# A change to a kernel

A Trainium2 kernel in raw Bass. Each change is traced through the code before it is run; then its result is given, and at the end why.

## The inputs

From the reference program:

~~~python
D_MODEL = 1024
BATCH = 1
SEQ = 512
DEPTH = 2
N_META = 16
BLOCK = 128
A_HEADS = 8
A_HEAD_DIM = 64
IDX_HEADS = 8
IDX_DIM = 64
TOPK_MAX = 256
N_BUCKETS = 32
MAX_DISTANCE = 128
B_HEADS = 4
B_QK_DIM = 128
B_V_DIM = 256
ROPE_BASE = 10000.0
C_HEADS = 16
C_HEAD_DIM = 64
D_FF = 2816
CONV_WIDTH = 3
EPS = 1e-6
A_Q = A_HEADS * A_HEAD_DIM
A_IQ = IDX_HEADS * IDX_DIM
B_QK = B_HEADS * B_QK_DIM
B_V = B_HEADS * B_V_DIM
EVEN_SPLITS = [A_Q, A_Q, A_Q, A_IQ, IDX_DIM, IDX_HEADS, B_QK, B_QK, B_V, B_V]
EVEN_IN = sum(EVEN_SPLITS)
EVEN_OUT = A_Q + B_V
C_W = C_HEADS * C_HEAD_DIM
ODD_IN = 3 * C_W
DEPTH_2 = 1
HEAD_DIM = 64
FOX_HEADS = 4
FOX_W = FOX_HEADS * HEAD_DIM
CONV_W = 256
CONV_K = 3
MLSTM_HEADS = 4
MLSTM_W = MLSTM_HEADS * HEAD_DIM
MLSTM_CHUNK = 64
SWA_Q_HEADS = 8
SWA_KV_HEADS = 2
SWA_W = SWA_Q_HEADS * HEAD_DIM
SWA_KV_W = SWA_KV_HEADS * HEAD_DIM
WINDOW = 128
Q_BLOCK = 128
REL_BUCKETS = 32
REL_MAX_DIST = 128
N_BRANCH = 4
IN_COLS = sum(SPLIT_SIZES)
def setup_inputs(seed=0):
    out = dict(first_inputs(seed))
    for name, value in second_inputs(seed + 1).items():
        if name != "x":
            out[name + "_2"] = value
    return out
def setup_inputs(seed=0):
    import zlib
    import numpy as np
    out = dict(_drawn_inputs(seed))
    spreads = {}
    factors = {'ffn_conv_b': 5.952,
     'fox_q_gain_2': 6.751,
     'fox_k_gain_2': 8.0,
     'mlstm_i_bias_2': 200.0,
     'mlstm_h_gain_2': 3.963,
     'swa_q_gain_2': 8.0,
     'swa_k_gain_2': 8.0,
     'swa_sinks_2': 171.665,
     'rel_bias_2': 2.968}
    for name, (base, spread) in spreads.items():
        noise = np.random.default_rng([zlib.crc32(name.encode()), seed]).standard_normal(out[name].shape)
        drawn = base * np.exp(spread * noise) if base else spread * noise
        out[name] = __import__('jax').numpy.asarray(drawn.astype(out[name].dtype))
    for name, factor in factors.items():
        out[name] = (out[name] * factor).astype(out[name].dtype)
    return out
~~~

## The kernel

This version passes the check below. Parts that the changes do not touch are left out, as marked.

~~~python
from contextlib import ExitStack, contextmanager
import numpy as np
import concourse.bass as bass
from concourse import mybir
F32 = mybir.dt.float32
F32R = mybir.dt.float32r
ALU = mybir.AluOpType
ACT = mybir.ActivationFunctionType
AX_X = mybir.AxisListType.X
P = 128
D = 1024
KB = D // P
# ... lines 13 to 45 left out
        self.sem, self.made, self.read = sem, Count(), {}
# ... lines 47 to 55 left out
class Stage:
    def __init__(self, name, first, units, trips=1):
        self.name, self.first, self.units, self.trips = name, first, units, trips
        self.advance = units // 4 if trips > 1 else 0
        assert trips == 1 or units % 4 == 0
        self.end = first + units * trips
def make_plan():
# ... lines 63 to 69 left out
    add("b_v0", 4), add("b_q0", 2), add("b_k0", 2), add("b_g0", 4)
    add("b_q1", 2), add("b_k1", 2), add("b_v1", 4)
# ... lines 72 to 89 left out
PLAN = make_plan()
# ... lines 91 to 119 left out
def program(nc, xT, w_all, params, consts, extra, sinks, relb1, relb2, scratch, out):
    ctx = ExitStack()
    with ctx:
# ... lines 123 to 128 left out
        ps = ctx.enter_context(nc.psum_tensor("ps", [P, 8, 512], F32))
# ... lines 130 to 193 left out
        sig = {n: signal(n) for n in (
# ... lines 195 to 197 left out
            "idx_dup_read", "p_scores", "p_lo", "p_logits", "p_exp", "p_scaled", "p_turned", "p_copied", "p_av",
# ... lines 199 to 219 left out
        def unit(stage, b, i=0):
            u = stage.first + b
# ... lines 222 to 230 left out
        def pe_first(pe, units, T, before=None, both=False):
            js, ns = unit(*units[3])
            xh, xl = normed(T)
            for group in [(k, units[:3]) for k in range(KB)] + [(k, units[3:]) for k in range(KB)]:
# ... lines 235 to 237 left out
                for stage, b in group[1]:
                    j, n = unit(stage, b)
                    if k == 0:
# ... lines 241 to 243 left out
                        elif stage.first + b >= 4:
# ... lines 245 to 251 left out
                if k == 1 and len(group[1]) == 3 and before is not None:
                    tables_product(pe, dsa_views()["tables"])
                if k == NORM_AT and len(group[1]) == 3:
                    if before is not None:
                        before.take(pe, "pe")
# ... lines 257 to 260 left out
        def three_products(pe, bank, j, k, x, blk, first, last, T=T1):
            for part, (w, x_) in enumerate(((wh, x[0]), (wh, x[1]), (wl, x[0]))):
                for h, (c0, c1) in enumerate(halves(T)):
                    mm = pe.matmul(ps[:, bank + h, 0:c1 - c0], w[:, j, k, :], moving(x_, blk, c0, c1),
                                   start=(first and part == 0), stop=(last and part == 2))
            return mm
        def woven_group(pe, u, k, bank, before, x=None, last=KB - 1, T=T1):
            j, n = u % 4, u // 4 + 1
            if k == 0:
                pe.wait_ge(split_ready[j], n)
                pe.wait_ge(acc_free[before % 4], before // 4 + 1)
            mm = three_products(pe, bank, j, k, x if x else normed(T), k, k == 0, k == last, T)
            if k == last:
                mm.then_inc(unit_done[j], 1)
        def woven_evac(v, u, bank, dst, scale=1.0):
# ... lines 276 to 286 left out
        def pe_units(pe, stage, T, src=None, blocks=tuple(range(KB)), groups=None, only=None, start=0, ready=None):
            sh, sl = src if src else normed(T)
            def body(i):
                for b in (range(stage.units) if only is None else only):
                    j, n = unit(stage, b, i)
                    pe.wait_ge(split_ready[j], n)
                    if stage.first + b >= 4:
# ... lines 294 to 340 left out
        def evac_act(act, stage, T, dst, func, only=None):
# ... lines 342 to 358 left out
        def norm_views(T, both=False):
# ... lines 360 to 376 left out
        def norm_act(act, stage, T, off, gain, first, then=None, both=False):
# ... lines 378 to 401 left out
            j, _ = unit(*first)
# ... lines 403 to 414 left out
        def norm_dve(v, stage, T, off, gain, first, both=False):
# ... lines 416 to 436 left out
            j, _ = unit(*first)
# ... lines 438 to 537 left out
        def ffn_pe(pe, l):
            T, TU = FFN_T[l]
            pe_first(pe, [(PLAN[f"ffn{l}_up0"], b) for b in range(4)], T)
            for c, (m0, n) in enumerate(CHUNKS):
                pe_units(pe, PLAN[f"ffn{l}_up{c}"], T, start=(c == 0))
                before = y_ready.reader("pe").value()
                pe_units(pe, PLAN[f"ffn{l}_down{c}"], TU, (YBLK[TU](Yh), YBLK[TU](Yl)), tuple(range(n)), ready=before)
                y_ready.take(pe, "pe", n)
        def turn_pe(pe, jobs, between=None, base=6, first=0):
            for n, (parts, _) in enumerate(jobs, first):
# ... lines 548 to 576 left out
        def turn_copy(eng, who, jobs, scale=1.0, between=None, base=6, first=0, centred=None):
            c = turn_count.setdefault(who, [0, 0])
            for n, (_, copies) in enumerate(jobs, first):
# ... lines 580 to 583 left out
                if centred is not None and who == "act":
                    eng.wait_ge(turn_done[q].sem, c[q])
                    turn_out[q].by(centred_copy(eng, centred, jobs[n - first], q, base))
# ... lines 587 to 643 left out
        S_BANK, F_BANK, T_BANK, O_AT, M_AT_BANK = 0, 4, 2, 6, 7
# ... lines 645 to 655 left out
        def pairs_pe(pe, cases, p, done=0, fill=None):
            N = len(cases)
            for n in range(N + 2):
                if fill:
                    fill(n, 0)
                if n < N:
                    c = cases[n]
                    if n:
                        pe.wait_ge(sig["p_logits"].sem, done + n)
# ... lines 665 to 689 left out
        def pairs_act(act, cases, p, done=0, fill=None):
            N = len(cases)
            for n in range(N + 2):
                if fill:
                    fill(n, 0)
                if n < N:
                    c, a = cases[n], n % 2
                    R, K = c["R"], c["K"]
                    act.wait_ge(sig["p_logits"].sem, done + n + 1)
# ... lines 699 to 717 left out
        def pairs_dve(v, cases, p, done=0, fill=None, between=None):
            N = len(cases)
            for n in range(N + 2):
                if fill:
                    fill(n, 0)
                if n < N:
# ... lines 724 to 734 left out
                    if c["sink"] is None:
                        sig["p_logits"].by(v.tensor_scalar(p["nm"][0:R, a], p["mx"][0:R, a], -1.0, None, ALU.mult))
                    else:
# ... lines 738 to 741 left out
                        sig["p_logits"].by(v.tensor_tensor(p["es"][:, a], c["sink"], p["nm"][:, a], ALU.add))
# ... lines 743 to 769 left out
            hank = Cut(at)(2048)
            at = cut.at
            V = cut(5 * 512, t=5)
            w = Cut(at)
            onehot, vec = [w(384, rows=33) for _ in range(2)], [w(384, rows=8) for _ in range(2)]
            relu = Cut(at)(4 * 512, a=2, h=2)
            A = cut(1344)
            at = cut.at
            tail = Cut(YW + KB * T1, Yf)
            p = pairs_views(cut, tail, 640)
            w = Cut(at)
            vT, iwT = w(4 * T1, b=4), w(T1)[64:72]
            cap = tail(P)
            split = Cut(cut.at, arena_r)
            TBh, TBl, ident_r = split(2048), split(2048), split(P)
            cut = Cut(split.at)
            iwt, m8, rel = cut(32, t=4), cut(8), [cut(8, rows=33) for _ in range(2)]
            PTm = cut(2 * P, h=2)
            masks = [None]
            for i in range(1, 5):
                a = sum(P * x + META for x in range(1, i))
                masks.append(A[:, a:a + P * i + META])
            heads = lambda t: t.rearrange("p (h c) -> p h c", h=8)
            return dict(q=YBLK[T1](Yf[:, 0:YW])[:, 4:8], k=YBLK[T1](Yf[:, YW:2 * YW])[:, 4:8], iq=iq, ikk=ikk, rq=rq,
                        rk=rk, rvT=rvT, V=V, relu=relu, masks=masks, p=p, vT=vT, iwT=iwT, cap=cap, TBh=heads(TBh),
                        TBl=heads(TBl), TBhl=(TBh, TBl), ident_r=ident_r, iwt=iwt, m8=m8, PTm=PTm,
                        tables=dict(rel=rel, onehot=onehot, vec=vec, hank=hank))
        def head(a, h, c0, c1):
            return a[64 * (h % 2):64 * (h % 2) + 64, h // 2, c0:c1]
        QTILE = [(0, META)] + [(META + P * i, META + P * i + P) for i in range(4)]
        def dsa_cases(d):
            cases = []
            for i, (q0, q1) in enumerate(QTILE):
                R, K = q1 - q0, P * i + META
                for b in range(4):
                    scores, src, tiles = [], [], []
                    for part in range(4):
                        for hh in range(2):
                            h = 2 * b + hh
                            bank = S_BANK + hh if i < 4 or hh == 0 else F_BANK
                            sc = both(bank) if i == 4 else ps[:, bank, :]
                            ql = head(d["q"], h, q0, q1)
                            one = d["ident_r"][0:R, 0:R]
                            if part == 0:
                                src.append(sc[0:R, 0:K])
                            if part == 0 and i:
                                scores.append((sc[0:R, 0:P * i], ql, head(d["k"], h, META, META + P * i), True))
                            if part == 1:
                                scores.append((sc[0:R, P * i:K], ql, head(d["k"], h, 0, META), i in (0, 4)))
                            for TB in (d["TBh"], d["TBl"]):
                                if part == 2 and i:
                                    w = min(2, i) * P
                                    scores.append((sc[0:R, P * i - w:P * i], one, TB[:, h, 2 * P - w:2 * P], False))
                                if part == 3 and i < 2:
                                    a = (P, P - META)[i]
                                    scores.append((sc[0:R, P * i:K], one, TB[0:R, h, a:a + META], False))
                    for s in range(i):
                        tiles.append((P * s, P, [ps[:, T_BANK + hh, P * s:P * s + R] for hh in range(2)],
                                      [d["p"]["PT"][:, hh, P * s:P * s + R] for hh in range(2)],
                                      [d["V"][:, s + 1, P * b + 64 * hh:P * b + 64 * hh + 64] for hh in range(2)]))
                    rows = P if i else META
                    meta = [ps[0:rows, M_AT_BANK, P * hh:P * hh + R] for hh in range(2)]
                    tiles.append((P * i, rows, meta, [d["PTm"][0:rows, hh, 0:R] for hh in range(2)],
                                  [d["V"][0:rows, 0, P * b + 64 * hh:P * b + 64 * hh + 64] for hh in range(2)]))
                    turned = ps[0:rows, M_AT_BANK, 0:2 * P].rearrange("p (h c) -> p h c", h=2)
                    copies = [(d["PTm"][0:rows, :, 0:R], turned[:, :, 0:R])]
                    if i:
                        copies.insert(0, (d["p"]["PT"][:, :, 0:P * i], ps[:, T_BANK:T_BANK + 2, 0:P * i]))
                    add = causal[0:META, 384:384 + META] if i == 0 else d["masks"][i]
                    cases.append(dict(R=R, K=K, scores=scores, src=src, add=[add, add], tiles=tiles, copies=copies,
                                      yh=YBLK[T1](Yh)[:, b, q0:q1], yl=YBLK[T1](Yl)[:, b, q0:q1], sink=None))
            return cases
        def dsa_turns(d):
            iw = [(d["iwT"][:, QTILE[i][0]:QTILE[i][1]], 8 * (i - 1), 64) for i in range(1, 5)]
            return [(iw, [(P, (0, 32), d["iwt"])])]
        def dsa_v_jobs(d):
            return [([(d["vT"][:, b, q0:q1], P * b) for b in range(4)], [(q1 - q0, (0, 512), d["V"][0:q1 - q0, i])])
                    for i, (q0, q1) in enumerate(QTILE)]
        AFILL = PLAN["a_v"].first
        BFILL = PLAN["b_v0"].first
# ... lines 850 to 855 stand in the diff
            d = dsa_views()
            pe_first(pe, [(PLAN["a_iq"], b) for b in range(4)], T1, before=sig["v_copied"])
            pe_units(pe, PLAN["a_small"], T1)
            for tick in range(TICKS):
                u = AFILL + tick // KB
                if tick == 10:
                    wait_evacuated(pe, PLAN["a_small"])
                    turn_pe(pe, dsa_turns(d), base=0)
                    for h, (c0, c1) in enumerate(halves(T1)):
                        mm = pe.matmul(ps[64:128, 2 + h, 0:264], ident[0:64, 0:64], d["ikk"][0:64, c0:c1], start=True,
                                       stop=True)
                    sig["idx_dup"].by(mm)
                if tick in INDEX:
                    m = INDEX[tick]
                    i, b = m // 4 + 1, m % 4
                    if m == 0:
                        turned_all(pe, "pe")
                        sig["idx_dup_read"].take(pe, "pe")
                    if m >= 2:
                        pe.wait_ge(sig["idx_relu"].sem, m - 1)
                    for hh in range(2):
                        mm = pe.matmul(ps[:, 2 * (m % 2) + hh, 0:P * i], head(d["iq"], 2 * b + hh, *QTILE[i]),
                                       d["ikk"][64 * hh:64 * hh + 64, META:META + P * i], start=True, stop=True)
                    sig["idx"].by(mm)
                if tick in VTURN:
                    if VTURN[tick] == 0:
                        pe.wait_ge(sig["idx_relu"].sem, 16)
                    turn_pe(pe, [dsa_v_jobs(d)[VTURN[tick]]], base=0, first=VTURN[tick])
                woven_group(pe, u, tick % KB, a_bank(u), u - 2 if u >= AFILL + 2 else u - 3)
            turned_all(pe, "pe")
            sig["tb_lo"].take(pe, "pe")
            def fill(n, part):
                if part:
                    return
                if n < 16:
                    u = BFILL + n // 2
                    for k in range(4 * (n % 2), 4 * (n % 2) + 4):
                        woven_group(pe, u, k, F_BANK, u - 1 if n >= 2 else u - 2)
                if n == 0:
# ... lines 895 to 900 stand in the diff
            split_after(act, PLAN["a_iq"], range(4))
            a = EXTRA["cap"][0]
            act.dma_start(d["cap"], extra[:, a:a + P]).then_inc(tables_landed.sem, 16)
            split_after(act, PLAN["a_small"], range(1))
            for tick in range(TICKS):
                if tick == 4:
                    tables_copy(act, d["tables"]["hank"], d["TBhl"][0])
                    act.preload_act_table_set("natural_log_exp_and_others")
                    act.wait_ge(cst_landed, 16)
                    act.activation(d["ident_r"], ident, ACT.Copy)
                if tick == 10:
                    turn_copy(act, "act", dsa_turns(d), 8 ** -0.5 * 64 ** -0.5, base=0)
                if tick in INDEX:
                    m = INDEX[tick]
                    i = m // 4 + 1
                    act.wait_ge(sig["idx"].sem, m + 1)
                    if m >= 2:
                        act.wait_ge(sig["idx_added"].sem, 2 * (m - 1))
                    sig["idx_relu"].by(act.activation(d["relu"][:, m % 2, :, 0:P * i],
                                                      ps[:, 2 * (m % 2):2 * (m % 2) + 2, 0:P * i], ACT.Relu))
                if tick in VTURN:
                    act.wait_ge(sig["idx_added"].sem, 32)
                    turn_copy(act, "act", [dsa_v_jobs(d)[VTURN[tick]]], base=0, first=VTURN[tick])
                if tick % KB == KB - 1:
                    woven_split(act, AFILL + tick // KB)
            pairs_act(act, dsa_cases(d), d["p"], 0, lambda n, part: n % 2 and n < 16 and not part and woven_split(act, BFILL + n // 2))
        def dsa_dve(v):
            d = dsa_views()
            evac_units(v, PLAN["a_iq"], T1, d["iq"])
            j, n = unit(PLAN["a_small"], 0)
            v.wait_ge(unit_done[j], n)
            r, w = cols(rs_view(T1), T1), ps[:, 2 * j:2 * j + 2, 0:264]
            v.tensor_tensor(cols(d["ikk"][0:64], T1), w[0:64], r[0:64], ALU.mult)
            v.tensor_tensor(cols(d["iwT"], T1), w[64:72], r[64:72], ALU.mult).then_inc(acc_free[j], 1)
            ROUNDS = (KEEP - META) // 8
            def top_k(i, r0, r1):
                rest = d["masks"][i][:, 0:P * i]
                if r0 == 0:
                    diag = rest[:, P * (i - 1):P * i]
                    dve.by(v.tensor_tensor(diag, diag, d["cap"], ALU.min))
                    dve.last(v)
                for _ in range(r0, r1):
                    dve.by(v.max(d["m8"], rest))
                    dve.last(v)
                    dve.by(v.match_replace(rest, d["m8"], rest, TAKEN))
                    dve.last(v)
                if r1 == ROUNDS:
                    dve.by(v.tensor_scalar(rest, rest, TAKEN_LIMIT, NEG, ALU.is_gt, ALU.mult))
                    dve.by(v.memset(d["masks"][i][:, P * i:P * i + META], 0.0))
                    dve.last(v)
                    if i == 1:
                        dve.by(v.tensor_tensor(rest, rest, causal[:, 384:512], ALU.add))
                        dve.last(v)
            dst = [(d["vT"], 1.0), (d["q"], 64 ** -0.5), (d["k"], 1.0)]
            for tick in range(TICKS):
                if tick == 4:
                    tables_split(v, d["tables"]["hank"], *d["TBhl"])
                    v.wait_ge(tables_landed.sem, 16)
                if tick == 10:
                    turn_copy(v, "dve", dsa_turns(d), base=0)
                    sig["idx_dup"].take(v, "dve")
                    sig["idx_dup_read"].by(v.tensor_copy(cols(d["ikk"][64:128], T1), ps[64:128, 2:4, 0:264]))
                    turned_all(v, "dve")
                if tick in INDEX:
                    m = INDEX[tick]
                    i, b = m // 4 + 1, m % 4
                    A = d["masks"][i][:, 0:P * i]
                    if m == 15:
                        v.memset(d["V"][:, 0], 0.0)
                        v.memset(d["p"]["L"][:, 1, 1, 192:640], 0.0)
                    v.wait_ge(sig["idx_relu"].sem, m + 1)
                    for hh in range(2):
                        r, w = d["relu"][:, m % 2, hh, 0:P * i], d["iwt"][:, i - 1, 2 * b + hh:2 * b + hh + 1]
                        if b == 0 and hh == 0:
                            ins = v.tensor_scalar(A, r, w, None, ALU.mult)
                        else:
                            ins = v.scalar_tensor_tensor(out=A, in0=r, scalar=w, in1=A, op0=ALU.mult, op1=ALU.add)
                        sig["idx_added"].by(ins)
                        sig["idx_added"].last(v)
                    if 4 <= m < 8:
                        top_k(1, (0, 4, 8, 11)[m - 4], (4, 8, 11, 14)[m - 4])
                    elif m >= 8:
                        top_k(2, (0, 2, 4, 6, 8, 10, 12, 13)[m - 8], (2, 4, 6, 8, 10, 12, 13, 14)[m - 8])
                if tick in VTURN:
                    turn_copy(v, "dve", [dsa_v_jobs(d)[VTURN[tick]]], base=0, first=VTURN[tick])
                if tick % KB == KB - 1:
                    b = tick // KB
                    woven_evac(v, AFILL + b, a_bank(AFILL + b), dst[b // 4][0][:, b % 4, :], dst[b // 4][1])
                if tick >= 74 and tick % 2 == 0:
                    r = (tick - 74) // 2
                    top_k(3, r, r + 1 if tick < 94 else ROUNDS)
            turned_all(v, "dve")
            made = [(d["rvT"], b) for b in range(4)] + [(d["rq"], 0), (d["rq"], 1), (d["rk"], 0), (d["rk"], 1)]
            def fill(n, part):
                if n % 2 and n < 16 and part == 0:
                    a, b = made[n // 2]
                    woven_evac(v, BFILL + n // 2, F_BANK, a[:, b, :])
            pairs_dve(v, dsa_cases(d), d["p"], 0, fill, lambda n: n < 7 and top_k(4, 2 * n, 2 * n + 2))
        class Fill:
            def __init__(self, do, groups):
                self.do, self.left = do, iter(groups)
            def __call__(self, n):
                for _ in range(n):
                    self.do(*next(self.left))
        def ret_views():
            cut = Cut()
            q, k = cut(2 * T1, b=2), cut(2 * T1, b=2)
            vT1 = Cut(0)(4 * T1, b=4)
            AT = cut(2 * TRI, b=2)
            vT0 = Cut(5 * T1)(4 * T1, b=4)
            V, G = cut(5 * 512, t=5), cut(4 * T1, b=4)
            cos, sin, decay, rt = cut(T1), cut(T1), cut(2 * T1, b=2), cut(T1)
            q1, k1 = cut(2 * T1, b=2), cut(2 * T1, b=2)
            sq, t, sums, rot = cut(2 * T1, b=2), cut(2 * T1, b=2), cut(4, q=2), cut(P)
            sd = Cut(YW + KB * T1, Yf)(T1)
            return dict(qk=((q, k), (q1, k1)), vT=(vT0, vT1), AT=AT, V=V, G=G, cos=cos, sin=sin, decay=decay, rt=rt,
                        sq=sq, t=t, sums=sums, rot=rot, sd=sd)
# ... lines 1018 to 1024 stand in the diff
            else:
                names = [("a_out", 8, 4), ("b_g1", 4, KB)]
            return [(PLAN[n].first + b, k, ks) for n, units, ks in names for b in range(units) for k in range(ks)]
# ... lines 1028 to 1034 stand in the diff
                woven_group(pe, u, k, R_FILL, before, (YBLK[T1](Yh), YBLK[T1](Yl)), ks - 1)
        def ret_fill_act(act, u, k, ks):
            if k == ks - 1:
                woven_split(act, u)
        def ret_fill_dve(v, u, k, ks):
            if k < ks - 1:
                return
            d = ret_views()
            q1, k1 = d["qk"][1]
            for name, dst in (("b_q1", q1), ("b_k1", k1), ("b_v1", d["vT"][1]), ("b_g1", d["G"])):
                b = u - PLAN[name].first
                if 0 <= b < PLAN[name].units:
                    woven_evac(v, u, R_FILL, dst[:, b, :])
            b = u - PLAN["a_out"].first
            if 0 <= b < PLAN["a_out"].units:
                v.wait_ge(unit_done[u % 4], u // 4 + 1)
                x = cols(X[:, b, :], T1)
                v.tensor_tensor(x, ps[:, R_FILL:R_FILL + 2, 0:264], x, ALU.add).then_inc(acc_free[u % 4], 1)
        def rot_pe(pe, d, g, n, bank):
            x = d["qk"][g][n // 2][:, n % 2, :]
            for h, (c0, c1) in enumerate(halves(T1)):
                mm = pe.matmul(ps[:, bank + h, 0:c1 - c0], d["rot"], x[:, c0:c1], start=True, stop=True)
            sig["rot_made"].by(mm)
        def rot_dve(v, d, g, n, bank):
            x = d["qk"][g][n // 2][:, n % 2, :]
            dve.by(v.tensor_tensor(d["rt"], x, d["cos"], ALU.mult))
            dve.last(v)
            v.wait_ge(sig["rot_made"].sem, 4 * g + n + 1)
            dve.by(v.tensor_tensor(cols(x, T1), ps[:, bank:bank + 2, 0:264], cols(d["sin"], T1), ALU.mult))
            dve.last(v)
            sig["rot_done"].by(v.tensor_tensor(x, d["rt"], x, ALU.add))
            sig["rot_done"].last(v)
        def ret_score(pe, d, g, n):
            hh, s, c0, c1 = RET_PIECES[n]
            q, k = d["qk"][g]
            R = KEYTILE[s][1]
            if n >= 2:
                pe.wait_ge(sig["ret_a"].sem, 12 * g + n - 1)
            sig["ret_s"].by(pe.matmul(ps[0:R, n % 2, 0:c1 - c0], k[:, hh, P * s:P * s + R], q[:, hh, c0:c1],
                                      start=True, stop=True))
        def ret_av(pe, d, g, i):
            hh, b = i // 2, i % 2
            bank = R_OUT + 2 * b
            if b == 0:
                pe.wait_ge(sig["ret_a"].sem, 12 * g + 6 * hh + 6)
            if 4 * g + i >= 2:
                pe.wait_ge(sig["ret_t"].sem, 4 * g + i - 1)
            for s in range(5):
                for h, (h0, h1) in enumerate(halves(T1)):
                    c0 = max(P * s, h0)
                    if c0 < h1:
                        a, R = TILE_AT[s] + c0 - P * s, KEYTILE[s][1]
                        mm = pe.matmul(ps[:, bank + h, c0 - h0:264], d["V"][0:R, s, 256 * hh + P * b:256 * hh + P * b + P],
                                       d["AT"][0:R, hh, a:a + h1 - c0], start=(s == 0), stop=(s == (2, 4)[h]),
                                       skip_group_check=True)
            sig["ret_o"].by(mm)
        def ret_var(pe, d, g, hh):
            pe.wait_ge(sig["ret_sum"].sem, 2 * g + hh + 1)
            if hh == 0:
                pe.wait_ge(sig["ret_a"].sem, 12 * g + 12)
            else:
                pe.wait_ge(sig["ret_std"].sem, 2 * g + 1)
            for h, (c0, c1) in enumerate(halves(T1)):
                mm = pe.matmul(ps[:, h, 0:264], ones, d["sq"][:, 0, c0:c1], start=True, stop=True)
            sig["ret_var"].by(mm)
# ... lines 1100 to 1110 stand in the diff
                if n >= 2:
                    pe.wait_ge(sig["rot_done"].sem, n - 1)
                rot_pe(pe, d, 0, n, ROT_BANK[n])
        def ret_pe(pe, g, fill):
            d = ret_views()
            if g == 0:
                pe.wait_ge(sig["rot_done"].sem, 3)
            else:
                pe.wait_ge(sig["rot_done"].sem, 8)
                pe.wait_ge(sig["ret_std"].sem, 2)
            fill(2)
            if g:
                pe.wait_ge(acc_free[(PLAN["b_v1"].end - 1) % 4], (PLAN["b_v1"].end - 1) // 4 + 1)
            turn_pe(pe, v_jobs(d["vT"][g], d["V"], T1, 4), lambda n: fill(2) if n < 4 else None, base=0)
            fill(4)
            turned_all(pe, "pe")
            pe.wait_ge(sig["rot_done"].sem, 4 * g + 4)
            if g:
                pe.wait_ge(tables_landed.sem, RET_TABLES[1])
            for n in range(12):
                ret_score(pe, d, g, n)
                fill(2)
                if n in (8, 10):
                    if g == 0 and n == 8:
                        wait_evacuated(pe, PLAN["b_g0"])
                    if g == 0 and n == 10:
                        pe.wait_ge(sig["rot_done"].sem, 4)
                    ret_av(pe, d, g, (n - 8) // 2)
            fill(2)
            ret_var(pe, d, g, 0)
            fill(6)
            ret_av(pe, d, g, 2)
            fill(2)
            ret_av(pe, d, g, 3)
            fill(4)
            ret_var(pe, d, g, 1)
            fill(4)
            for n in range(4):
                if g == 0:
                    if n == 0:
                        pe.wait_ge(sig["ret_std"].sem, 2)
                        pe.wait_ge(acc_free[(PLAN["b_k1"].end - 1) % 4], (PLAN["b_k1"].end - 1) // 4 + 1)
                    elif n == 1:
                        pe.wait_ge(sig["ret_t"].sem, 4)
                    else:
                        pe.wait_ge(sig["rot_done"].sem, 4 + n - 1)
                    rot_pe(pe, d, 1, n, ROT_BANK[n])
                fill(2)
        def ret_square(act, d, g, i):
            act.wait_ge(sig["ret_o"].sem, 4 * g + i + 1)
            bank = R_OUT + 2 * (i % 2)
            sig["ret_sq"].by(act.activation(cols(d["sq"][:, i % 2], T1), ps[:, bank:bank + 2, 0:264], ACT.Square))
        def ret_root(act, d, g, hh):
            act.wait_ge(sig["ret_var"].sem, 2 * g + hh + 1)
            if g or hh:
                act.wait_ge(sig["ret_t"].sem, 4 * g + 2 * hh)
            rsqrt(act, sig["ret_std"], cols(d["sd"], T1), ps[:, 0:2, 0:264], eps[:, 0:1], 1 / 256)
        def ret_hi(act, d, g, hh):
            for b in range(2):
                act.wait_ge(sig["ret_y"].sem, 4 * g + 2 * hh + b + 1)
                sig["ret_hi"].by(act.activation(YBLK[T1](Yh)[:, ret_block(g, 2 * hh + b)], d["t"][:, b], ACT.Copy))
        def ret_silu(act, d, hh):
            for b in (2 * hh, 2 * hh + 1):
                u = PLAN["b_g1"].first + b
                act.wait_ge(acc_free[u % 4], u // 4 + 1)
                sig["gate_act"].by(act.activation(d["G"][:, b, :], d["G"][:, b, :], ACT.Silu))
        def ret_first_act(act):
            d = ret_views()
            for name, dst, n in (("cos", d["cos"], T1), ("sin", d["sin"], T1), ("rot", d["rot"], P),
                                 ("decay", d["decay"].rearrange("p b t -> p (b t)"), 2 * T1)):
                a = EXTRA[name][0]
                act.dma_start(dst, extra[:, a:a + n]).then_inc(tables_landed.sem, 16)
            evac_act(act, PLAN["b_g0"], T1, d["G"], ACT.Silu)
        def ret_act(act, g, fill):
            d = ret_views()
            act.preload_act_table_set("natural_log_exp_and_others")
            if g:
                act.wait_ge(sig["ret_a"].sem, 12)
                a = EXTRA["decay"][0] + 2 * T1
                act.dma_start(d["decay"].rearrange("p b t -> p (b t)"), extra[:, a:a + 2 * T1])\
# ... lines 1191 to 1244 left out
        def ret_first_dve(v):
            d = ret_views()
            v.wait_ge(tables_landed.sem, RET_TABLES[0])
            for n in range(4):
                woven_evac(v, PLAN["b_g0"].first + n, G0_BANK[n], d["G"][:, n, :])
                rot_dve(v, d, 0, n, ROT_BANK[n])
        def ret_dve(v, g, fill):
# ... lines 1252 to 1272 left out
            for n in range(4):
                if g == 0:
                    rot_dve(v, d, 1, n, ROT_BANK[n])
# ... lines 1276 to 1279 left out
        def b_out_pe(pe):
# ... lines 1281 to 1285 left out
            for ks in (range(4), range(4, 6), range(6, 8)):
                pe.wait_ge(sig["ret_lo"].sem, ks[-1] + 1)
                for b in range(4):
                    u = st.first + b
# ... lines 1290 to 1311 left out
        CQK = PLAN["c_qk"]
# ... lines 1313 to 1338 left out
        def stick_group(pe, u, k):
            c = CQK.first + u
            woven_group(pe, c, k, UB, c - 1 if u else c - 4)
# ... lines 1342 to 1356 left out
        def stick_z(pe, n):
# ... lines 1358 to 1360 left out
            if x == 0:
                before, filled = unit(CQK, 2 * b + 1)
                pe.wait_ge(acc_free[before], filled)
# ... lines 1364 to 1485 left out
        def stick_evac(v, u):
            q_k = stick_qk(u // 2)[u % 2]
            woven_evac(v, CQK.first + u, UB, q_k[:, ::-1] if u % 2 else q_k, 1.0 if u % 2 else 64 ** -0.5)
        def stick_dve(v):
# ... lines 1490 to 1501 left out
            for n in range(STEPS + 2):
# ... lines 1503 to 1505 left out
                if n < STEPS:
                    w, keep, rest = STEP_WIDTH[x], d["keep"][x], d["rest"][x]
                    v.wait_ge(sig["s_made"].sem, n + 1)
                    for hh in range(2):
                        for at, k, first in STEP_SCANS[x]:
                            r = rest[:, hh * w + at:hh * w + at + k]
                            dve.by(v.tensor_tensor_scan(r, r, d["start"][:, first:first + k], 0.0, ALU.mult, ALU.add))
# ... lines 1513 to 1523 left out
        WOVEN = PLAN["woven"].first
        WOVEN_GROUPS = [(WOVEN + u, k) for u in range(PLAN["woven"].units) for k in range(KB)]
        def fill_bank(u):
            return F_BANK + (u - WOVEN) % 2
        def fill_pe(pe, u, k):
            before = u - 2 if u >= WOVEN + 2 else max(x for x in range(WOVEN) if x % 4 == F_BANK // 2)
            woven_group(pe, u, k, fill_bank(u), before, T=T2)
# ... lines 1531 to 1607 left out
        def fox_cases(d):
            cases = []
            for t in range(4):
                for b in range(2):
# ... lines 1612 to 1618 left out
                    tiles = [(P * s, P, [ps[:, T_BANK + hh, P * s:P * s + P] for hh in range(2)],
# ... lines 1620 to 1622 left out
                    cases.append(dict(
                        R=P, K=K, scores=scores, src=[ps[:, hh, 0:K] for hh in range(2)],
                        add=[d["NC"][:, 2 * b + hh, 0:K] for hh in range(2)], tiles=tiles,
                        copies=[(d["f_PT"][:, :, 0:K], ps[:, T_BANK:T_BANK + 2, 0:K])],
# ... lines 1627 to 1911 left out
        def swa_cases(d):
            cases = []
            sink = d["sink"].rearrange("p (a b) -> p b a", a=2)
            for b in range(4):
                for t in range(4):
# ... lines 1917 to 1922 left out
                    tiles = [(P * a, P, [ps[:, T_BANK + hh, P * a:P * a + P] for hh in range(2)],
# ... lines 1924 to 1926 left out
                    cases.append(dict(
                        R=P, K=K, scores=scores, src=[ps[:, hh, 0:K] for hh in range(2)],
                        add=[d["TB"][:, b + 4 * hh, 0:K][:, ::-1] for hh in range(2)], tiles=tiles,
                        copies=[(d["s_PT"][:, :, 0:K], ps[:, T_BANK:T_BANK + 2, 0:K])], sink=sink[:, b],
# ... lines 1931 to 2008 left out
        def merge_pe(pe):
# ... lines 2010 to 2014 left out
            before = y_ready.reader("pe").value()
# ... lines 2016 to 2019 left out
            u = PLAN["merge_out"].first
            ready = [(b, range(0, 6)) for b in range(4)] + [(b, range(6, 8)) for b in range(4)]
            for b, ks in ready + [(b, range(8)) for b in range(4, 8)]:
                for k in ks:
                    if b == 0:
                        pe.wait_ge(y_ready.sem, before + k + 1)
                    woven_group(pe, u + b, k, 2 * ((u + b) % 4), u + b - 4, (d["hi"], d["lo"]), T=T2)
# ... lines 2027 to 2237 left out
def lay_weights(a):
# ... lines 2239 to 2278 left out
    first = np.concatenate([a["w_fox_out_2"][0], a["w_conv_out_2"][0]], 0)
    second = np.concatenate([a["w_mlstm_out_2"][0], a["w_swa_out_2"][0][order]], 0)
    for i in range(4):
        for b in range(4):
            many(w, 3340 + 1024 * b + 256 * i, 2)
        many(first, 256 * i, 2), many(second, 256 * i, 2)
# ... lines 2285 to 2330 left out
~~~

## The check

Each version is built for the chip and then run in the instruction-level simulator with its race detector on. The run must end, and the outputs must be finite and agree with the reference within bounds. A version can fail by a data race, a semaphore race, a deadlock, NaN or inf, wrong values, a read of memory that it has not written, or a refusal by the build. The simulator fills memory that was never written with NaN and refuses most reads of bytes that still belong to an earlier tile.

## Change 1, to the kernel above

~~~diff
--- before.py
+++ after.py
@@ -850,6 +850,7 @@
         TICKS = 12 * KB
         INDEX = {12 + 4 * m: m for m in range(16)}
         VTURN = {78 + 3 * n: n for n in range(5)}
+        G0_BANK = (F_BANK, T_BANK, F_BANK, T_BANK)
         def a_bank(u):
             return F_BANK + 2 * ((u - AFILL) % 2)
         def dsa_pe(pe):
@@ -895,6 +896,12 @@
                     pe.wait_ge(acc_free[(BFILL - 1) % 4], (BFILL - 1) // 4 + 1)
                 if n == 16:
                     pe.wait_ge(acc_free[(BFILL + 7) % 4], (BFILL + 7) // 4 + 1)
+                if n >= 20:
+                    u = PLAN["b_g0"].first
+                    if n == 20:
+                        pe.wait_ge(sig["p_logits"].sem, 20)
+                    for k in range(4 * (n - 20), 4 * (n - 20) + 4):
+                        woven_group(pe, u, k, G0_BANK[0], u - 1)
             pairs_pe(pe, dsa_cases(d), d["p"], 0, fill)
         def dsa_act(act):
             d = dsa_views()
@@ -1018,7 +1025,7 @@
         R_FILL, R_OUT = 2, 4
         RET_PIECES = [(hh, *p) for hh in range(2) for p in PIECES]
         RET_TABLES = (16 + 64, 16 + 80)
-        G0_BANK, ROT_BANK = (2, 4, 2, 4), (0, 6, 0, 6)
+        ROT_BANK = (0, 6, 0, 6)
         def ret_groups(g):
             if g == 0:
                 names = [("b_q1", 2, KB), ("b_k1", 2, KB), ("b_v1", 4, KB)]
@@ -1028,7 +1035,7 @@
         def ret_block(g, i):
             return 4 * (1 - g) + i
         def ret_fill_pe(pe, u, k, ks):
-            before = PLAN["b_g0"].first + 2 if u == PLAN["b_q1"].first else u - 1
+            before = PLAN["b_g0"].first + 3 if u == PLAN["b_q1"].first else u - 1
             if ks == KB:
                 woven_group(pe, u, k, R_FILL, before)
             else:
@@ -1100,11 +1107,10 @@
         def ret_first_pe(pe):
             d = ret_views()
             u = PLAN["b_g0"].first
-            pe.wait_ge(sig["p_logits"].sem, 20)
             for n in range(4):
                 if n == 1:
                     pe.wait_ge(sig["p_lo"].sem, 20)
-                for k in range(KB):
+                for k in range(KB if n else 0):
                     woven_group(pe, u + n, k, G0_BANK[n], u + n - 2 if n >= 2 else u - 1)
                 if n == 0:
                     pe.wait_ge(tables_landed.sem, RET_TABLES[0])
~~~

### Trace

1. The diff by hunk.
 - Hunk 1 defines `G0_BANK = (F_BANK, T_BANK, F_BANK, T_BANK)`, which is (4, 2, 4, 2), beside `VTURN`.
 - Hunk 2 adds to the TensorE `fill` of the attention pairs. For n = 20 and 21 it issues four k steps each of unit `b_g0.first` into banks 4 and 5, with a wait for `p_logits` >= 20 at n = 20.
 - Hunk 3 drops the old `G0_BANK` of (2, 4, 2, 4) and keeps `ROT_BANK` = (0, 6, 0, 6).
 - Hunk 4 changes the predecessor of unit `b_q1.first` from `b_g0.first + 2` to `+ 3`.
 - Hunk 5 removes the `p_logits` wait from `ret_first_pe` and issues no k step for n = 0 there.

2. Names and trip counts. `F_BANK` and `T_BANK` are set by `S_BANK, F_BANK, T_BANK, O_AT, M_AT_BANK = 0, 4, 2, 6, 7`, above the new line and in the same function. `fill`, `ret_first_pe` and `ret_first_dve` all look up the one tuple. `dsa_cases` makes 5 x 4 = 20 cases, and `for n in range(N + 2)` gives n = 0..21. At n = 20, k runs 0..3; at n = 21, k runs 4..7. `fill` returns at once when `part` is set, so each n issues its four steps once. k = 0 starts the group and k = 7 stops it and increments `unit_done[j]`. All eight steps are present exactly once, since `range(KB if n else 0)` is empty for n = 0.

3. Are the weights of unit `b_g0.first` split by then? `BFILL` is `b_v0.first`; b_v0 4, b_q0 2 and b_k0 2 make eight units, so `b_g0.first` is BFILL + 8. ScalarE calls `woven_split(act, BFILL + n // 2)` at odd n < 16, for BFILL..BFILL+7. The body is left out. The counts in `split_after(act, PLAN["a_iq"], range(4))` followed by `a_small` and the twelve tick units fit a rule that finishing unit u releases the split of u + 4. BFILL + 8 is then made ready at n = 9. `woven_group` waits on `split_ready[j]` at k = 0 in any case, so the data are guarded, and the split depends on nothing TensorE issues after n = 20.

4. Are banks 4 and 5 free at n = 20? Their users are the fill units for n < 16 and the hh = 1 scores of cases 16..19, through `bank = S_BANK + hh if i < 4 or hh == 0 else F_BANK` and `both(bank)`. Unit BFILL + 7 is evacuated by VectorE's fill at n = 15, and TensorE waited for it at n == 16. It also reappears as `before` = u - 1. For case 19, the existing loop writes case n's scores only after `pe.wait_ge(sig["p_logits"].sem, done + n)`: case 17 overwrites banks 4 and 5 after count 17. The new wait for 20 is that same guard one case on, and `p_logits` is raised by an instruction that uses the maximum `mx`, after the scores have been consumed. ScalarE waits for `p_logits` before its exp; its operand is in left-out lines, but the reuse from case 16 to 19 rests on the same count. The bank is protected.

5. Can the wait for 20 hang? It needs VectorE's logits of case 19, which need the case 19 scores issued by TensorE at n = 19. Those stand before `fill(20, 0)`. VectorE's earlier tails need TensorE work of n = 18 or 19, also already issued. The form matches iteration n waiting for count n, so nothing later on TensorE is required.

6. Does the open accumulation group in banks 4 and 5 meet other writes at n = 20 or 21? The remaining transposes use `T_BANK + hh` = 2, 3 with up to 512 columns, the meta block uses bank 7 and the output is at 6. Scores are issued only for n < 20. No `start` touches banks 4 or 5 between k = 0 and k = 7. The Trainium skill on PSUM says `first_mm` clears bits only in its own bank and quadrants, so the split group keeps its partial sums.

7. `ret_first_pe`, with the first wait removed. For n = 0 only the rotation is issued, into banks 0 and 1, last read as scores of case 19. TensorE already passed `p_logits` >= 20 at fill n = 20, earlier on the same in-order queue, so the ordering survives.
 For n = 1 the group goes to banks 2 and 3, whose last contents are case 19's transposes. `pe.wait_ge(sig["p_lo"].sem, 20)` comes first; the low half of case 19's output can exist only after its AV product, which consumed the copies out of banks 2 and 3. The rotation into 6 and 7 follows the same wait.
 For n = 2, bank 4 is reused; `before` is u + 0, the unit in bank 4. For n = 3, bank 2 is reused; `before` is u + 1, the unit in bank 2. Both match the new tuple.

8. Evacuation. `ret_first_dve` uses `woven_evac(v, ..., G0_BANK[n], ...)`, so VectorE reads 4, 2, 4, 2, the banks written. Unit 0's `unit_done` rises earlier, but the reader and its destination `d["G"]` stay where they were. `evac_act` for b_g0 is not given a bank; the passing code's tuple (2, 4, 2, 4) reused banks over four consecutive j values, so a read of bank 2 * j could not have served it, and no bank argument needs updating.

9. The handover to `R_FILL` = 2. Unit `b_q1.first` writes banks 2 and 3. The last b_g0 unit there is n = 3 now, instead of n = 2. `before` = `b_g0.first + 3` waits for exactly that evacuation. Could it deadlock? Unit +3 is issued whole in `ret_first_pe`, and VectorE evacuates it before `rot_dve` 3, needing rotation 2 done, whose matmul was issued earlier. It closes.

10. Later users of banks 4 and 5. `ret_av` i = 0 writes `R_OUT` = 4 only after `wait_evacuated(pe, PLAN["b_g0"])` at n == 8, which covers unit +2 in bank 4. The turn and score work uses banks 0 and 1 after `rot_done` >= 3, unchanged. `ret_av` i = 1 uses 6 and 7 after `rot_done` >= 4.

11. Source data. The moved unit reads the normed input and weight slot j, the same sources as later b_g0 units, so nothing has to be produced between the old and new places. Products, their order over k and the scale are unchanged, and no new storage is taken.

12. Weighing. The riskiest new access is the write of banks 4 and 5 at n = 20, right after case 19's scores; it is closed by `pe.wait_ge(sig["p_logits"].sem, 20)`. The swapped banks are matched by the predecessors in `ret_first_pe` and by `+ 3` in `ret_fill_pe`. The left-out bodies of `pairs_act` and `evac_act` leave a small residue. The forecast is that the version passes.

Verdict before the run: it passes the check (chance of passing: 92 in 100).

### Result

The version passed the check.

## Why change 1 passed

A near version failed with a data race:

~~~text
PsumBankConflict: PSUM bank conflict (core 0): DVE READ(ps) and the earlier PE WRITE(ps) both use PSUM bank 2, partitions 0-31, and nothing orders them: the earlier instruction is PE instruction #1881 and engine DVE is only synchronized with PE instructions through #1868.
Prior Instruction I-2200 :  PE Matmult out=[dt.float32@ps_set+1024:[[4096, 128], [1, 264]]] in=[dt.float32r@Hh_set+640:[[5120, 128], [1, 264]], dt.float32r@wl_set+1152:[[4096, 128], [1, 128]]] start_tensor_calc=False stop_tensor_calc=False tile_size=(128, 128) tile_position=(0, 0) 
[cut]
~~~

From that version to this one:

~~~diff
--- before.py
+++ after.py
@@ -1036,5 +1036,5 @@
             return 4 * (1 - g) + i
         def ret_fill_pe(pe, u, k, ks):
-            before = PLAN["b_g0"].first + 2 if u == PLAN["b_q1"].first else u - 1
+            before = PLAN["b_g0"].first + 3 if u == PLAN["b_q1"].first else u - 1
             if ks == KB:
                 woven_group(pe, u, k, R_FILL, before)
~~~

The place most easily broken is the handover of bank 2 to the ret fill. `R_FILL` is 2, and unit `b_q1.first` is the first to write there.

With the old tuple (2, 4, 2, 4), the last `b_g0` unit in bank 2 was `first + 2`. With `G0_BANK = (F_BANK, T_BANK, F_BANK, T_BANK)`, which is (4, 2, 4, 2), it is `first + 3`.

`woven_group` waits at k = 0 on `acc_free` of `before`, so where no other wait covers the bank's last reader, as here, `before` must name the bank's last occupant. `ret_pe` waits for `rot_done` >= 3 before its first `fill(2)`. That count does not help, because `ret_first_dve` evacuates unit 3 only after `rot_dve` 2 has produced it. Only `PLAN["b_g0"].first + 3` orders TensorE behind that read.

The near version differs in this value alone, `+ 2`. Its message reports a DVE READ of bank 2 unordered with the earlier PE WRITE #1881, with DVE synchronized only through #1868. The likely pair is the evacuation of unit `first + 3` and a `b_q1` matmul. The deciding rule, in the message and the Trainium skill on PSUM, is that two engines' accesses to one bank and quadrant must be ordered.

On a chip. No chip run of this version is shown, and a pass in the simulator leaves that open.

The trace in hindsight. The forecast was right. Step 9 decided it: the last `b_g0` unit in bank 2 is n = 3, and `+ 3` waits for its evacuation. The near version's failure confirms that no other wait covers it. Step 12 ranked the write of banks 4 and 5 at n = 20 as riskiest, yet it also listed the `+ 3`.

Steps 3 and 8 rested on left-out bodies: `woven_split` and `split_after` in one, `evac_act` in the other. Step 8's inference about a 2 * j bank was a guess. Step 4 leaned on left-out lines of `pairs_dve` and `pairs_act`, and step 10 on the unseen bank choice of the turn code. The pass settles these doubts for the simulator only.

To carry over. When a change permutes the PSUM banks of a run of units, recompute for the next user of each bank which unit occupied it last, and check that its wait names that unit's evacuation, not an earlier one's.
